# A change to a kernel

A Trainium2 kernel in Tile for eight cores. Each change is traced through the code before it is run; then its result is given, and at the end why.

## The inputs

From the reference program:

~~~python
D_MODEL = 2048
BATCH = 1
SEQ = 256
DEPTH = 1
D_FF = 5504
SSD_D_INNER = 2048
SSD_HEAD_DIM = 64
SSD_HEADS = SSD_D_INNER // SSD_HEAD_DIM
SSD_GROUPS = 4
SSD_HEADS_PER_GROUP = SSD_HEADS // SSD_GROUPS
SSD_STATE = 128
SSD_CONV = 4
SSD_CHUNK = 128
SSD_CONV_DIM = SSD_D_INNER + 2 * SSD_GROUPS * SSD_STATE
S5_WIDTH = 1024
S5_GROUP_SIZE = 16
S5_GROUPS = S5_WIDTH // S5_GROUP_SIZE
S5_STATE = 64
OFF_XBC = SSD_D_INNER
OFF_DT = OFF_XBC + SSD_CONV_DIM
OFF_U = OFF_DT + SSD_HEADS
OFF_GATES = OFF_U + S5_WIDTH
IN_COLS = OFF_GATES + 2 * D_MODEL
N_ADA = 9
EPS = 1e-6
kernel_name = "hybrid_ssd_s5_gated_macaron_block"
~~~

The reference program's inputs, by name, type and shape, before any split over the cores:

~~~text
x: bfloat16 [1, 256, 2048]
c: bfloat16 [1, 2048]
w_ada: bfloat16 [1, 2048, 18432]
b_ada: bfloat16 [1, 18432]
norm_ffn1: bfloat16 [1, 2048]
w_ffn1_in: bfloat16 [1, 2048, 11008]
w_ffn1_out: bfloat16 [1, 5504, 2048]
norm_mix: bfloat16 [1, 2048]
w_in: bfloat16 [1, 2048, 10272]
conv_w: bfloat16 [1, 4, 3072]
conv_b: bfloat16 [1, 3072]
dt_bias: bfloat16 [1, 32]
a_log: bfloat16 [1, 32]
d_ssd: bfloat16 [1, 32]
ssd_norm_w: bfloat16 [1, 2048]
w_a_proj: bfloat16 [1, 2048, 2048]
s5_lambda_re: bfloat16 [1, 64, 64]
s5_lambda_im: bfloat16 [1, 64, 64]
s5_b_re: bfloat16 [1, 64, 64, 16]
s5_b_im: bfloat16 [1, 64, 64, 16]
s5_c_re: bfloat16 [1, 64, 16, 64]
s5_c_im: bfloat16 [1, 64, 16, 64]
s5_d: bfloat16 [1, 64, 16]
s5_log_dt: bfloat16 [1, 64]
w_b_glu: bfloat16 [1, 1024, 4096]
w_out: bfloat16 [1, 2048, 2048]
norm_ffn2: bfloat16 [1, 2048]
w_ffn2_in: bfloat16 [1, 2048, 11008]
w_ffn2_out: bfloat16 [1, 5504, 2048]
norm_final: bfloat16 [2048]
~~~

## The kernel

This version passes the check below. Parts that the changes do not touch are left out, as marked.

~~~python
import math
from concourse import mybir
import concourse.bass as bass
import concourse.tile as tile
BF = mybir.dt.bfloat16
F32 = mybir.dt.float32
HF = mybir.dt.float16
I32 = mybir.dt.int32
AF = mybir.ActivationFunctionType
ALU = mybir.AluOpType
AX = ("core_a", "core_b", "hbm")
D = 2048
FF = 5504
FL = 688
FP = 704
EPS = 1e-6
OFF_XBC = 2048
OFF_DT = 5120
OFF_U = 5152
OFF_G = 6176
MAGIC = 12582912.0
TWO_PI = 6.2831850
HID_S = 1.0 / 64
SND_S = 1.0 / 16
XG_S = 1.0 / 16
DEPTH = 3
def input_shard_spec():
    return {
        "w_ffn1_out": (None, AX, None),
        "w_ffn2_out": (None, AX, None),
        "w_a_proj": (None, None, AX),
        "w_out": (None, None, AX),
        "norm_ffn1": (None, AX),
        "norm_mix": (None, AX),
        "norm_ffn2": (None, AX),
        "norm_final": (AX,),
        "ssd_norm_w": (None, AX),
        "dt_bias": (None, AX),
        "a_log": (None, AX),
        "d_ssd": (None, AX),
        "s5_lambda_re": (None, AX, None),
        "s5_lambda_im": (None, AX, None),
        "s5_b_re": (None, AX, None, None),
        "s5_b_im": (None, AX, None, None),
        "s5_c_re": (None, AX, None, None),
        "s5_c_im": (None, AX, None, None),
        "s5_d": (None, AX, None),
        "s5_log_dt": (None, AX),
    }
def kernel(tc, ins, outs):
    nc = tc.nc
    out = outs[0]
    V, S, G, T = nc.vector, nc.scalar, nc.gpsimd, nc.tensor
    pid = nc.partition_id()
    pid_g = pid // 2
    def spdma(o, i):
        return nc.sync.dma_start(out=o, in_=i)
    big = []
    gate = [None]
    def wdma(o, i, after=None):
        d = nc.sync.dma_start(out=o, in_=i)
        if len(big) >= DEPTH:
            tc.add_manual_dep(d.ins, big[-DEPTH].ins.name,
                              mybir.DependencyInfo(mybir.DependencyClass.Sync, mybir.DependencyReason.DATA),
                              reason="bounded queue")
        if gate[0] is not None:
            tc.add_manual_dep(d.ins, gate[0].ins.name,
                              mybir.DependencyInfo(mybir.DependencyClass.Sync, mybir.DependencyReason.DATA),
                              reason="leave the queues to an exchange")
            gate[0] = None
        big.append(d)
        return d
# ... lines 73 to 79 left out
    ):
        def tmp(shape, dt, name, tag="tmp", bufs=5):
            return act.tile(shape, dt, name=name, tag=tag, bufs=bufs)
        def small(shape, dt, name):
            return cst.tile(shape, dt, name=name)
        def acc(name, shape=(128, 512), dt=F32):
            return psp.tile(list(shape), dt, name=name, tag="acc", bufs=5)
        def msc(name, shape=(128, 512), dt=F32):
            return psp.tile(list(shape), dt, name=name, tag="msc", bufs=3)
        RS = rcv.tile([128, 8, 2, 256], HF, name="RS")
        R1 = rcv.tile([128, 8, 2, 258], HF, name="R1")
        R2 = rcv.tile([128, 8, 2, 258], HF, name="R2")
        mods1 = rcv.tile([128, 8, 4], F32, name="mods1")
        ssg = [rcv.tile([128, 8, 2], F32, name=f"ssg{i}") for i in range(4)]
# ... lines 94 to 99 left out
        with coll as cc:
            sem_i = [0]
            def bcast(o, i, acq=None, **pat):
                s = cc.sems[sem_i[0]]
                sem_i[0] += 1
                inc = cc.remote_dma_broadcast_einops(o, i, remote_sem=s, **pat)
                cc.wait_inc(s, 16, acquire=[o if acq is None else acq])
            ident = small([128, 128], BF, "ident")
            ones_bf = small([128, 128], BF, "ones_bf")
# ... lines 109 to 130 left out
            def load_ada(m):
                ts_ = []
                for q in range(2):
                    t = wts.tile([128, 8, 256], BF, name=f"ada{m}_{q}", tag="ada", bufs=4)
                    for e in range(2):
                        wdma(t[:, 4 * e:4 * e + 4, :],
                             wadav[:, 8 * q + 4 * e:8 * q + 4 * e + 4, bass.ds(pid * 256 + 2048 * m, 256)])
                    ts_.append(t)
                return ts_
            def load_ffn_in(w, nm, hook=None):
                return list(load_ffn_in_gen(w, nm, hook))
            def load_ffn_in_gen(w, nm, hook=None):
                wv = w[0].rearrange("(k p) c -> p k c", p=128)
                for q in range(4):
                    t = wts.tile([128, 4, 1440], BF, name=f"{nm}_{q}", tag="big", bufs=6)
                    for e in range(2):
                        for ab in range(2):
                            wdma(t[:, 2 * e:2 * e + 2, 752 * ab:752 * ab + FL],
                                 wv[:, 4 * q + 2 * e:4 * q + 2 * e + 2, bass.ds(pid * FL + FF * ab, FL)])
                            if hook:
                                hook()
                    yield t
            def pad_ffn_in(ts_):
                for t in ts_:
                    tc.keep_in_program_order(V.memset(t[:, :, FL:FP], 0.0))
                    tc.keep_in_program_order(V.tensor_copy(t[:, :, 704:752], t[:, :, 1392:1440]))
            def load_ffn_out(w, nm):
                t = wts.tile([128, 6, 2048], BF, name=nm, tag="outw", bufs=1)
                if nm == "wo1":
                    G.memset(t[:, 5, :], 0.0)
                wv = w[0, 0:640, :].rearrange("(k p) c -> p k c", p=128)
                for q in range(5):
                    for e in range(2):
                        wdma(t[:, q, 1024 * e:1024 * e + 1024], wv[:, q, 1024 * e:1024 * e + 1024])
                wdma(t[0:48, 5, :], w[0, 640:688, :])
                if nm == "wo2":
                    wdma(t[48:128, 5, :], w[0, 560:640, :])
                return t
# ... lines 169 to 175 left out
            pend = []
            def prow(key, n, src):
                rowsB[key] = cur[0]
                pend.append((prB[cur[0]:cur[0] + n, :], src))
                cur[0] += n
# ... lines 181 to 215 left out
            def hook():
                for _ in range(2):
                    nxt = next(pend_i, None)
                    if nxt is not None:
                        spdma(*nxt)
# ... lines 221 to 229 left out
            def ada_mod(m):
                ps = msc(f"psm{m}", (128, 2))
                for h in range(2):
                    for k in range(16):
                        mv = T.matmul(ps[:, h:h + 1], lhsT=wada[m][k // 8][:, k % 8, 128 * h:128 * h + 128],
                                 rhs=c_act[:, k:k + 1], start=(k == 0), stop=(k == 15))
                        if h == 0 and k == 0:
                            tc.keep_in_program_order(mv)
                for h in range(2):
                    V.tensor_tensor(out=modc[:, m, h:h + 1], in0=ps[:, h:h + 1],
                                    in1=colA[:, 16 + 9 * h + m:17 + 9 * h + m], op=ALU.add)
            def gain(name, norm_col, m):
                g = small([128, 2], F32, name)
                V.scalar_tensor_tensor(out=g[:], in0=modc[:, m, :], scalar=1.0, in1=norm_col,
                                       op0=ALU.add, op1=ALU.mult)
                return g
            def ffn1_in(h, w_in, hid):
                V.memset(hid[:, 5, :], 0.0)
                pss = [(acc if j < 5 else msc)(f"pf1_{j}", (128, 2, 256)) for j in range(6)]
                def group(j, q):
                    for ab in range(2 if j < 5 else 1):
                        c0 = 752 * ab + 128 * j
                        for k in range(4 * q, 4 * q + 4):
                            T.matmul(pss[j][:, ab, :], lhsT=w_in[q][:, k % 4, c0:c0 + 128], rhs=h[:, k, :],
                                     start=(k == 0 and ab == 0), stop=(k == 15), skip_group_check=True)
                for q in range(3):
                    for j in range(5):
                        group(j, q)
                    yield
                for j in range(6):
                    if j == 5:
                        pad_ffn_in(w_in)
                        for q in range(3):
                            group(j, q)
                    group(j, 3)
                    sa = tmp([128, 256], F32, f"sa1_{j}", tag="sa", bufs=3)
                    if j < 5:
                        S.activation(out=sa[:], in_=pss[j][:, 0, :], func=AF.Silu)
                        V.scalar_tensor_tensor(out=hid[:, j, :], in0=pss[j][:, 1, :], scalar=HID_S, in1=sa[:],
                                               op0=ALU.mult, op1=ALU.mult)
                    else:
                        S.activation(out=sa[64:112, :], in_=pss[j][0:48, 0, :], func=AF.Silu)
                        V.scalar_tensor_tensor(out=hid[0:48, j, :], in0=pss[j][64:112, 0, :], scalar=HID_S,
                                               in1=sa[64:112, :], op0=ALU.mult, op1=ALU.mult)
                yield
            ssx = small([128, 2], F32, "ssx")
            junk = [tmp([128, 2048], BF, f"junk{i}") for i in range(2)]
            S.activation(out=junk[0][:], in_=xt[0][:], func=AF.Square, accum_out=ssx[:, 0:1])
            V.scalar_tensor_tensor(out=junk[1][:], in0=xt[1][:], scalar=1.0, in1=xt[1][:],
                                   op0=ALU.mult, op1=ALU.mult, accum_out=ssx[:, 1:2])
            rsx = small([128, 2], F32, "rsx")
            V.tensor_scalar(out=rsx[:], in0=ssx[:], scalar1=1.0 / D, scalar2=EPS, op0=ALU.mult, op1=ALU.add)
            G.tensor_tensor(out=rsx[:], in0=rsx[:], in1=mhalf[:, 0:2], op=ALU.pow)
            xh = [tmp([128, 2048], HF, f"xh{i}") for i in range(2)]
            for i in range(2):
                V.tensor_scalar(out=xh[i][:], in0=xt[i][:], scalar1=rsx[:, i:i + 1], scalar2=None, op0=ALU.mult)
            xnT = [tmp([128, 8, 256], HF, f"xnT{i}") for i in range(2)]
            for q in range(4):
                ps = acc(f"psx{q}", (128, 4, 256), HF)
                for kk in range(4):
                    for i in range(2):
                        k = 4 * q + kk
                        T.transpose(ps[:, kk, 128 * i:128 * i + 128], xh[i][:, 128 * k:128 * k + 128], ident_h[:])
                dst = xnT[q // 2][:, 4 * (q % 2):4 * (q % 2) + 4, :]
                if q % 2 == 0:
                    S.copy(out=dst, in_=ps[:])
                else:
                    V.tensor_copy(dst, ps[:])
            ada_mod(1)
            ada_mod(0)
            mine1 = small([128, 4], F32, "mine1")
            V.scalar_tensor_tensor(out=mine1[:, 0:2], in0=modc[:, 1, :], scalar=1.0, in1=colA[:, 34:36],
                                   op0=ALU.add, op1=ALU.mult)
            V.tensor_copy(mine1[:, 2:4], modc[:, 0, :])
            bcast(mods1[:], mine1[:], repeat="R p f -> S p R f")
            h1 = act.tile([128, 16, 256], HF, name="h1", tag="h", bufs=1)
            for k in range(16):
                r, h = k // 2, k % 2
                if h == 0:
                    V.tensor_scalar(out=h1[:, k, :], in0=xnT[k // 8][:, k % 8, :], scalar1=mods1[:, r, h:h + 1],
                                    scalar2=mods1[:, r, 2 + h:3 + h], op0=ALU.mult, op1=ALU.add)
                else:
                    S.activation(out=h1[:, k, :], in_=xnT[k // 8][:, k % 8, :], func=AF.Identity,
                                 scale=mods1[:, r, h:h + 1], bias=mods1[:, r, 2 + h:3 + h])
            hid1 = act.tile([128, 6, 256], HF, name="hid1", tag="hid", bufs=1)
            f1 = ffn1_in(h1, wf1, hid1)
            next(f1)
            xres = act.tile([128, 2, 256], F32, name="xres", tag="xf", bufs=2)
            psr = acc("psr", (128, 2, 256), BF)
            for h in range(2):
                for i in range(2):
                    T.transpose(psr[:, h, 128 * i:128 * i + 128], xsl[:, i, 128 * h:128 * h + 128], ident[:])
            V.tensor_copy(xres[:], psr[:])
            psB = msc("psB", (128, 50), BF)
            T.transpose(psB[:, 0:nB], prB[0:nB, :], ident[0:nB, 0:nB])
            colB = small([128, 50], F32, "colB")
            V.tensor_copy(colB[:, 0:nB], psB[:, 0:nB])
            def cB(key, n=1):
                return colB[:, rowsB[key]:rowsB[key] + n]
            s5r = tmp([4, 3, 128], F32, "s5r")
# ... lines 330 to 348 left out
            def s4(name):
                return small([128, 4], F32, name)
            def tt(o, a, b, op):
                V.tensor_tensor(out=o, in0=a, in1=b, op=op)
            def ts(o, a, s1, s2, o0, o1):
                V.tensor_scalar(out=o, in0=a, scalar1=s1, scalar2=s2, op0=o0, op1=o1)
            def wrap(o, a, scratch):
                ts(scratch, a, MAGIC, -MAGIC, ALU.add, ALU.add)
                tt(o, a, scratch, ALU.subtract)
# ... lines 358 to 453 left out
            KORD = [2 * r + hf for hf in range(2) for r in range(8)]
            def ffn2_tools(R, w_in):
                pf = {}
                def part(j, ab, half):
                    if half == 0:
                        pf[j, ab] = acc(f"pf2_{j}{ab}", (128, 257))
                    c0 = 752 * ab + 128 * j
                    for r in range(8):
                        k = 2 * r + half
                        T.matmul(pf[j, ab][:], lhsT=w_in[k // 4][:, k % 4, c0:c0 + 128], rhs=R[:, r, half, 0:257],
                                 start=(half == 0 and r == 0), stop=(half == 1 and r == 7))
                return pf, part
            EARLY = [(0, 0), (0, 1), (1, 0), (1, 1), (2, 0)]
            def ffn2_in(pf, part, rs_fn, w_in):
                hid = act.tile([128, 6, 256], HF, name="hid2", tag="hid", bufs=1)
# ... lines 469 to 503 left out
                return hid
            def ffn_out(tag, hid, w_out, fill=None):
                for half in range(2):
                    snd = tmp([128, 8, 256], HF, f"snd{tag}{half}")
                    pos = [acc(f"po{tag}{half}{s2}", (128, 2, 256)) for s2 in range(4)]
                    def mm(s2, e, j):
                        c0 = 256 * (2 * s2 + e) + 128 * half
                        T.matmul(pos[s2][:, e, :], lhsT=w_out[:, j, c0:c0 + 128], rhs=hid[:, j, :],
                                 start=(j == 0 and e == 0), stop=(j == 5), skip_group_check=True)
# ... lines 513 to 529 left out
                def sum_half(half):
                    ps = msc(f"pr{tag}{half}", (128, 256))
                    for r in range(8):
                        T.matmul(ps[:], lhsT=ident_h[:], rhs=RS[:, r, half, :], start=(r == 0), stop=(r == 7))
                    return ps
                return sum_half
            hg = small([128, 2], F32, "hg1")
            def fill_a():
                ada_mod(2)
                V.tensor_scalar(out=hg[:], in0=modc[:, 2, :], scalar1=0.5 / SND_S, scalar2=None, op0=ALU.mult)
# ... lines 540 to 542 left out
            wi = [wts.tile([128, 4, 1440], BF, name=f"wi_{q}", tag="big", bufs=6) for q in range(4)]
            wiv = ins["w_in"][0].rearrange("(k p) c -> p k c", p=128)
            CU, CB, CC, CX, CDT, CZ, CGA, CGB = 0, 128, 256, 384, 640, 672, 928, 1184
# ... lines 546 to 555 left out
            def load_wi(lo, hi):
                for dst, src, n in segs[lo:hi]:
                    for q in range(4):
                        wdma(wi[q][:, :, dst:dst + n], wiv[:, 4 * q:4 * q + 4, bass.ds(src, n)])
# ... lines 560 to 566 left out
            def fill1(half):
                if half == 0:
                    ada_mod(3)
            sum1 = ffn_out("1", hid1, wo1, fill1)
            def ss_cols(tag, sq):
                ps = msc(f"pss{tag}", (128, 2))
                for t in range(2):
                    for half in range(2):
                        T.matmul(ps[:, t:t + 1], lhsT=sq[:, half, 128 * t:128 * t + 128], rhs=ones_bf[:, 0:1],
                                 start=(half == 0), stop=(half == 1))
                col = small([128, 2], F32, f"ssc{tag}")
                V.tensor_copy(col[:], ps[:])
                return col
            def resid(tag, sum_half, gcol, xprev, gnext, m=None, sg=None, R=None, between=None):
                xnew = act.tile([128, 2, 256], F32, name=f"x{tag}", tag="xf", bufs=2)
                xg = act.tile([128, 2, 258], HF, name=f"xg{tag}", tag="xg", bufs=3)
                sq = act.tile([128, 2, 256], BF, name=f"sq{tag}", tag="xg", bufs=3)
# ... lines 584 to 612 left out
                def rs_fn():
                    ps = msc(f"psn{tag}", (128, 256))
                    for t in range(2):
                        T.matmul(ps[:, 128 * t:128 * t + 128], lhsT=ones_f[:], rhs=dg[:, t, :], start=True, stop=True)
                    rst = act.tile([128, 256], F32, name=f"rst{tag}", tag="f1k", bufs=2)
                    V.tensor_copy(rst[:], ps[:])
                    return rst
                return xnew, rs_fn
            G2 = gain("G2", cB("nmix", 2), 4)
            V.tensor_scalar(out=G2[:], in0=G2[:], scalar1=XG_S, scalar2=None, op0=ALU.mult)
            PROJ = [CU, CB, CC, CDT, CX, CX + 128, CZ, CZ + 128, CGA, CGA + 128, CGB, CGB + 128]
            pj = {}
            def proj_part(c0, half):
                m = 4 if c0 == CDT else 128
                if half == 0:
                    pj[c0] = acc(f"pj{c0}", (128, 257))
                for r in range(8):
                    k = 2 * r + half
                    mm = T.matmul(pj[c0][0:m, :], lhsT=wi[k // 4][:, k % 4, c0:c0 + m], rhs=R1[:, r, half, 0:257],
                                  start=(half == 0 and r == 0), stop=(half == 1 and r == 7))
                    if c0 == CU and half == 1 and r == 0:
                        gate[0] = mm
            def proj_first():
                for c0 in PROJ[0:5]:
                    proj_part(c0, 0)
            x1, rs2 = resid("1", sum1, hg, xres, G2, 3, ssg[0], R1, proj_first)
            rst2 = []
# ... lines 640 to 644 left out
            mixw = wts.tile([128, 12288], BF, name="mixw", tag="outw", bufs=1)
# ... lines 646 to 657 left out
                    wdma(t[:, 4 * e:4 * e + 4, :], tv[:, 4 * e:4 * e + 4, :])
            for m in (5, 6):
                wada[m] = load_ada(m)
            def inproj(name, c0, m=128):
                if c0 not in pj:
                    proj_part(c0, 0)
                    proj_part(c0, 1)
                ps = pj[c0]
                t = tmp([128, 256], F32, "t" + name, tag="ta", bufs=2)
                bi = tmp([128, 2], F32, "bi" + name, tag="bi", bufs=3)
                V.tensor_copy(bi[0:m, 0:1], ps[0:m, 256:257])
                V.tensor_tensor(out=t[0:m, :], in0=ps[0:m, 0:256], in1=rst2[0][0:m, :], op=ALU.mult)
                return t, bi
            tu, bi = inproj("psu", CU)
            mixb = act.tile([128, 4096], BF, name="mixb", tag="h", bufs=1)
            uT = mixb[:, 2432:2688]
            S.activation(out=uT[:], in_=tu[:], func=AF.Identity, bias=bi[:, 0:1])
            bu = tmp([128, 2, 4, 256], BF, "bu")
            for q in range(2):
                for jj in range(2):
                    ps = msc(f"psbu{q}{jj}", (128, 2, 256))
                    for e in range(2):
                        T.matmul(ps[:, e, :], lhsT=bT[:, q, 2 * jj + e, :], rhs=uT[:], start=True, stop=True)
                    S.copy(out=bu[:, q, 2 * jj:2 * jj + 2, :], in_=ps[:])
            win = tmp([128, 2, 4, 256], BF, "win")
            wt = tmp([128, 2, 4, 256], BF, "wt")
            wsc, st, s2_ = bu, win, wt
            def scan(q, j):
                V.tensor_tensor_scan(out=wsc[:, q, j, :], data0=mg[:, j:j + 1].broadcast_to([128, 256]),
                                     data1=win[:, q, j, :], initial=0.0, op0=ALU.mult, op1=ALU.add)
            s5_steps = [
                lambda: tt(win[:, 0], bu[:, 0], cosT[:], ALU.mult),
                lambda: tt(wt[:, 0], bu[:, 1], sinT[:], ALU.mult),
                lambda: tt(win[:, 0], win[:, 0], wt[:, 0], ALU.add),
                lambda: tt(win[:, 1], bu[:, 1], cosT[:], ALU.mult),
                lambda: tt(wt[:, 1], bu[:, 0], sinT[:], ALU.mult),
                lambda: tt(win[:, 1], win[:, 1], wt[:, 1], ALU.subtract),
            ]
            s5_steps += [lambda q=q, j=j: scan(q, j) for q in range(2) for j in range(4)]
            s5_steps += [
                lambda: tt(st[:, 0], wsc[:, 0], cosT[:], ALU.mult),
                lambda: tt(s2_[:, 0], wsc[:, 1], sinT[:], ALU.mult),
                lambda: tt(st[:, 0], st[:, 0], s2_[:, 0], ALU.subtract),
                lambda: tt(st[:, 1], wsc[:, 0], sinT[:], ALU.mult),
                lambda: tt(s2_[:, 1], wsc[:, 1], cosT[:], ALU.mult),
                lambda: tt(st[:, 1], st[:, 1], s2_[:, 1], ALU.add),
            ]
            s5_it = iter(s5_steps)
            def s5_go(n):
                for _ in range(n):
                    f = next(s5_it, None)
                    if f is None:
                        return
                    f()
            xpad = tmp([128, 4, 259], BF, "xpad")
            V.memset(xpad[:, :, 0:3], 0.0)
            xc = mixb[:, 0:1024].rearrange("p (i f) -> p i f", i=4)
            def conv(i, dg, bias):
                ps = msc(f"pcv{i}", (128, 256))
                for t in range(4):
                    T.matmul(ps[:], lhsT=diag[:, 4 * dg + t, :], rhs=xpad[:, i, t:t + 256], start=(t == 0), stop=(t == 3))
                S.activation(out=xc[:, i, :], in_=ps[:], func=AF.Silu, bias=bias)
            for i, (c0, dg, key) in enumerate(((CB, 2, "cbB"), (CC, 3, "cbC"), (CX, 0, "cb0"), (CX + 128, 1, "cb1"))):
                t, bi = inproj(f"psx_{i}", c0)
                S.activation(out=xpad[:, i, 3:259], in_=t[:], func=AF.Identity, bias=bi[:, 0:1])
                conv(i, dg, cB(key))
                s5_go(3)
            td, bid = inproj("psd", CDT, 4)
            V.tensor_tensor(out=bid[0:4, 1:2], in0=bid[0:4, 0:1], in1=dtbf[:], op=ALU.add)
            BT, CT = xc[:, 0, :], xc[:, 1, :]
            dtv = small([4, 256], F32, "dtv")
            S.activation(out=dtv[:], in_=td[0:4, :], func=AF.Softplus, bias=bid[0:4, 1:2])
            dav = act.tile([4, 256], F32, name="dav", tag="f1k", bufs=2)
            V.tensor_scalar(out=dav[:], in0=dtv[:], scalar1=aneg[:], scalar2=None, op0=ALU.mult)
            csv = small([4, 256], F32, "csv")
            V.tensor_tensor_scan(out=csv[:], data0=ones_f[0:4, 0:1].broadcast_to([4, 256]), data1=dav[:], initial=0.0, op0=ALU.mult, op1=ALU.add)
            psT = msc("psT", (128, 4, 4))
            for c in range(2):
                T.transpose(psT[:, c, :], csv[:, 128 * c:128 * c + 128], ident_f[0:4, 0:4])
                T.transpose(psT[:, 2 + c, :], dtv[:, 128 * c:128 * c + 128], ident_f[0:4, 0:4])
            ctc = small([128, 4, 4], F32, "ctc")
            V.tensor_copy(ctc[:], psT[:])
            zs = mixb[:, 1024:1536].rearrange("p (i f) -> p i f", i=2)
            for i in range(2):
                t, bi = inproj(f"psz{i}", CZ + 128 * i)
                S.activation(out=zs[:, i, :], in_=t[:], func=AF.Silu, bias=bi[:, 0:1])
            s5_go(4)
            psCB = msc("psCB", (128, 384))
            T.matmul(psCB[:, 0:256], lhsT=BT[:, 0:128], rhs=CT[:, 0:256], start=True, stop=True)
            T.matmul(psCB[:, 256:384], lhsT=BT[:, 128:256], rhs=CT[:, 128:256], start=True, stop=True)
            cbm = mixb[:, 2048:2432]
            V.tensor_tensor(out=cbm[:], in0=psCB[:], in1=maskf[:], op=ALU.mult)
            psXT = msc("psXT", (128, 2, 256), BF)
            for c in range(2):
                for i in range(2):
                    T.transpose(psXT[:, c, 128 * i:128 * i + 128], xc[:, 2 + i, 128 * c:128 * c + 128], ident[:])
            xdt = mixb[:, 1536:2048].rearrange("p (c h d) -> p c h d", c=2, h=4)
            for c in range(2):
                V.tensor_tensor(out=xdt[:, c], in0=psXT[:, c, :].rearrange("p (h d) -> p h d", h=4),
                                in1=ctc[:, 2 + c, :].unsqueeze(2).broadcast_to([128, 4, 64]), op=ALU.mult)
            Mt = []
            for hp in range(2):
                psS = msc(f"psS{hp}", (128, 2, 256))
                E = tmp([128, 2, 384], F32, f"E{hp}")
                for e in range(2):
                    hh = 2 * hp + e
                    T.matmul(psS[:, e, :], lhsT=ident_f[0:4, hh:hh + 1].broadcast_to([4, 128]), rhs=csv[:], start=True, stop=True)
                    V.tensor_scalar(out=E[:, e, 0:256], in0=psS[:, e, :], scalar1=ctc[:, 0, hh:hh + 1], scalar2=0.0,
                                    op0=ALU.subtract, op1=ALU.min)
                    V.tensor_scalar(out=E[:, e, 256:384], in0=psS[:, e, 128:256], scalar1=ctc[:, 1, hh:hh + 1],
                                    scalar2=0.0, op0=ALU.subtract, op1=ALU.min)
                dec = tmp([128, 2, 384], BF, f"dec{hp}")
                S.activation(out=dec[:], in_=E[:], func=AF.Exp)
                V.tensor_tensor(out=dec[:], in0=dec[:], in1=cbm[:].unsqueeze(1).broadcast_to([128, 2, 384]), op=ALU.mult)
                Mt.append(dec)
            s5_go(2)
            yw = small([128, 2, 256], BF, "yw")
            ysq = act.tile([128, 2, 256], BF, name="ysq", tag="xg", bufs=3)
            yv = act.tile([128, 2, 256], F32, name="yv", tag="f2k", bufs=1)
            for i in range(2):
                psY = msc(f"psY{i}", (128, 256))
                for e in range(2):
                    hh = 2 * i + e
                    o = psY[64 * e:64 * e + 64, :]
                    T.matmul(o, lhsT=xdt[:, 0, hh, :], rhs=Mt[i][:, e, 0:256], start=True, stop=False)
                    T.matmul(o[:, 128:256], lhsT=xdt[:, 1, hh, :], rhs=Mt[i][:, e, 256:384], start=False, stop=True)
                V.scalar_tensor_tensor(out=yv[:, i, :], in0=xc[:, 2 + i, :], scalar=dcol[:, i:i + 1], in1=psY[:],
                                       op0=ALU.mult, op1=ALU.add)
                V.tensor_tensor(out=yv[:, i, :], in0=yv[:, i, :], in1=zs[:, i, :], op=ALU.mult)
                S.activation(out=yw[:, i, :], in_=yv[:, i, :], func=AF.Copy, scale=cB("ssdn", 2)[:, i:i + 1])
                V.tensor_tensor(out=ysq[:, i, :], in0=yv[:, i, :], in1=yv[:, i, :], op=ALU.mult)
                bcast(R2[:, :, i, 0:256].bitcast(BF), yw[:, i, :], repeat="R p f -> S p R f")
            colz = ss_cols("z", ysq)
            bcast(ssg[2][:], colz[:], repeat="R p f -> S p R f")
            s5_go(100)
            psyb = msc("psyb", (128, 256))
            for q in range(2):
                for j in range(4):
                    T.matmul(psyb[:], lhsT=cT[:, q, j, :], rhs=st[:, q, j, :], start=(q == 0 and j == 0),
                             stop=(q == 1 and j == 3))
            ybv = act.tile([128, 256], F32, name="ybv", tag="f1k", bufs=2)
            V.scalar_tensor_tensor(out=ybv[:], in0=uT[:], scalar=cB("s5d"), in1=psyb[:], op0=ALU.mult, op1=ALU.add)
            gb = small([128, 256], HF, "gb")
            S.activation(out=gb[:], in_=ybv[:], func=AF.Gelu_apprx_tanh)
            gbr = RS[:, :, 0, :]
            bcast(gbr, gb[:], repeat="R p f -> S p R f")
            gt = small([128, 2, 2, 256], BF, "gt")
            for ab, c0 in ((0, CGA), (1, CGB)):
                for i in range(2):
                    t, bi = inproj(f"psg{ab}{i}", c0 + 128 * i)
                    V.tensor_scalar(out=bi[:, 1:2], in0=bi[:, 0:1], scalar1=0.5, scalar2=None, op0=ALU.mult)
                    S.activation(out=gt[:, ab, i, :], in_=t[:], func=AF.Tanh, scale=0.5, bias=bi[:, 1:2])
            wf2 += list(wf2g)
            qb = small([128, 2, 256], BF, "qb")
            for i in range(2):
                ps = acc(f"pgl{i}", (128, 2, 256))
                for ab in range(2):
                    for k in range(8):
# ... lines 816 to 828 left out
            V.tensor_scalar(out=rgc[:], in0=rgc[:], scalar1=1.0 / 512, scalar2=EPS, op0=ALU.mult, op1=ALU.add)
            rgp = small([128, 8], F32, "rgp")
            G.tensor_tensor(out=rgp[:], in0=rgc[:].rearrange("p t g -> p (t g)"), in1=mhalf[:], op=ALU.pow)
            psGT = msc("psGT", (8, 128))
            tc.keep_in_program_order(T.transpose(psGT[:], rgp[:], ident_f[:]))
            rgr = small([8, 128], F32, "rgr")
            V.tensor_copy(rgr[:], psGT[:])
            rgb = tmp([128, 4, 256], BF, "rgb")
            for gp in range(2):
# ... lines 838 to 844 left out
            yn = act.tile([128, 16, 256], HF, name="yn", tag="h", bufs=1)
# ... lines 846 to 851 left out
            m1 = act.tile([128, 2, 256], F32, name="m1", tag="f2k", bufs=1)
# ... lines 853 to 860 left out
            def sum2(i):
                ps = msc(f"pwo{i}", (128, 256))
                for k in KORD:
                    T.matmul(ps[:], lhsT=wo[:, k, 128 * i:128 * i + 128], rhs=R1[:, k // 2, k % 2, 0:256],
                             start=(k == 0), stop=(k == 15))
                return ps
# ... lines 867 to 870 left out
            def ffn2_first():
                for j, ab in EARLY:
                    part(j, ab, 0)
# ... lines 874 to 906 left out
~~~

## The check

Each version is built for the chip and then run in the instruction-level simulator with its race detector on. The run must end, and the outputs must be finite and agree with the reference within bounds. A version can fail by a data race, a semaphore race, a deadlock, NaN or inf, wrong values, a read of memory that it has not written, or a refusal by the build. The simulator fills memory that was never written with NaN and refuses most reads of bytes that still belong to an earlier tile. Tile gives a tile its slot at its first write; tiles of one tag take their slots in the order in which the code first writes them, while other ready work may be reordered; a deadlock over slots is found when the kernel is built.

## Change 1, to the kernel above

~~~diff
--- before.py
+++ after.py
@@ -24,6 +24,14 @@
 SND_S = 1.0 / 16
 XG_S = 1.0 / 16
 DEPTH = 3
+class InOrder:
+    def __init__(self, tc, eng):
+        self.tc, self.eng = tc, eng
+    def __getattr__(self, name):
+        f = getattr(self.eng, name)
+        def call(*args, **kwargs):
+            return self.tc.keep_in_program_order(f(*args, **kwargs))
+        return call
 def input_shard_spec():
     return {
         "w_ffn1_out": (None, AX, None),
@@ -50,15 +58,16 @@
 def kernel(tc, ins, outs):
     nc = tc.nc
     out = outs[0]
-    V, S, G, T = nc.vector, nc.scalar, nc.gpsimd, nc.tensor
+    V, S, G, T = (InOrder(tc, e) for e in (nc.vector, nc.scalar, nc.gpsimd, nc.tensor))
+    Q = InOrder(tc, nc.sync)
     pid = nc.partition_id()
     pid_g = pid // 2
     def spdma(o, i):
-        return nc.sync.dma_start(out=o, in_=i)
+        return Q.dma_start(out=o, in_=i)
     big = []
     gate = [None]
     def wdma(o, i, after=None):
-        d = nc.sync.dma_start(out=o, in_=i)
+        d = Q.dma_start(out=o, in_=i)
         if len(big) >= DEPTH:
             tc.add_manual_dep(d.ins, big[-DEPTH].ins.name,
                               mybir.DependencyInfo(mybir.DependencyClass.Sync, mybir.DependencyReason.DATA),
@@ -152,8 +161,8 @@
                     yield t
             def pad_ffn_in(ts_):
                 for t in ts_:
-                    tc.keep_in_program_order(V.memset(t[:, :, FL:FP], 0.0))
-                    tc.keep_in_program_order(V.tensor_copy(t[:, :, 704:752], t[:, :, 1392:1440]))
+                    V.memset(t[:, :, FL:FP], 0.0)
+                    V.tensor_copy(t[:, :, 704:752], t[:, :, 1392:1440])
             def load_ffn_out(w, nm):
                 t = wts.tile([128, 6, 2048], BF, name=nm, tag="outw", bufs=1)
                 if nm == "wo1":
@@ -231,10 +240,8 @@
                 ps = msc(f"psm{m}", (128, 2))
                 for h in range(2):
                     for k in range(16):
-                        mv = T.matmul(ps[:, h:h + 1], lhsT=wada[m][k // 8][:, k % 8, 128 * h:128 * h + 128],
+                        T.matmul(ps[:, h:h + 1], lhsT=wada[m][k // 8][:, k % 8, 128 * h:128 * h + 128],
                                  rhs=c_act[:, k:k + 1], start=(k == 0), stop=(k == 15))
-                        if h == 0 and k == 0:
-                            tc.keep_in_program_order(mv)
                 for h in range(2):
                     V.tensor_tensor(out=modc[:, m, h:h + 1], in0=ps[:, h:h + 1],
                                     in1=colA[:, 16 + 9 * h + m:17 + 9 * h + m], op=ALU.add)
@@ -280,28 +287,33 @@
             rsx = small([128, 2], F32, "rsx")
             V.tensor_scalar(out=rsx[:], in0=ssx[:], scalar1=1.0 / D, scalar2=EPS, op0=ALU.mult, op1=ALU.add)
             G.tensor_tensor(out=rsx[:], in0=rsx[:], in1=mhalf[:, 0:2], op=ALU.pow)
-            xh = [tmp([128, 2048], HF, f"xh{i}") for i in range(2)]
+            dgx = tmp([128, 2, 128], HF, "dgx", tag="dg", bufs=1)
             for i in range(2):
-                V.tensor_scalar(out=xh[i][:], in0=xt[i][:], scalar1=rsx[:, i:i + 1], scalar2=None, op0=ALU.mult)
+                V.tensor_scalar(out=dgx[:, i, :], in0=ident_f[:], scalar1=rsx[:, i:i + 1], scalar2=None, op0=ALU.mult)
+            ada_mod(1)
             xnT = [tmp([128, 8, 256], HF, f"xnT{i}") for i in range(2)]
-            for q in range(4):
-                ps = acc(f"psx{q}", (128, 4, 256), HF)
-                for kk in range(4):
+            def x_part(q):
+                ps = acc(f"psx{q}", (128, 2, 256))
+                for kk in range(2):
                     for i in range(2):
-                        k = 4 * q + kk
-                        T.transpose(ps[:, kk, 128 * i:128 * i + 128], xh[i][:, 128 * k:128 * k + 128], ident_h[:])
-                dst = xnT[q // 2][:, 4 * (q % 2):4 * (q % 2) + 4, :]
+                        k = 2 * q + kk
+                        T.matmul(ps[:, kk, 128 * i:128 * i + 128], lhsT=xt[i][:, 128 * k:128 * k + 128],
+                                 rhs=dgx[:, i, :], start=True, stop=True)
+                dst = xnT[q // 4][:, 2 * (q % 4):2 * (q % 4) + 2, :]
                 if q % 2 == 0:
                     S.copy(out=dst, in_=ps[:])
                 else:
                     V.tensor_copy(dst, ps[:])
-            ada_mod(1)
+            for q in range(5):
+                x_part(q)
             ada_mod(0)
             mine1 = small([128, 4], F32, "mine1")
             V.scalar_tensor_tensor(out=mine1[:, 0:2], in0=modc[:, 1, :], scalar=1.0, in1=colA[:, 34:36],
                                    op0=ALU.add, op1=ALU.mult)
             V.tensor_copy(mine1[:, 2:4], modc[:, 0, :])
             bcast(mods1[:], mine1[:], repeat="R p f -> S p R f")
+            for q in range(5, 8):
+                x_part(q)
             h1 = act.tile([128, 16, 256], HF, name="h1", tag="h", bufs=1)
             for k in range(16):
                 r, h = k // 2, k % 2
@@ -620,7 +632,7 @@
                 return xnew, rs_fn
             G2 = gain("G2", cB("nmix", 2), 4)
             V.tensor_scalar(out=G2[:], in0=G2[:], scalar1=XG_S, scalar2=None, op0=ALU.mult)
-            PROJ = [CU, CB, CC, CDT, CX, CX + 128, CZ, CZ + 128, CGA, CGA + 128, CGB, CGB + 128]
+            PROJ = [CDT, CU, CB, CC, CX, CX + 128, CZ, CZ + 128, CGA, CGA + 128, CGB, CGB + 128]
             pj = {}
             def proj_part(c0, half):
                 m = 4 if c0 == CDT else 128
@@ -630,7 +642,7 @@
                     k = 2 * r + half
                     mm = T.matmul(pj[c0][0:m, :], lhsT=wi[k // 4][:, k % 4, c0:c0 + m], rhs=R1[:, r, half, 0:257],
                                   start=(half == 0 and r == 0), stop=(half == 1 and r == 7))
-                    if c0 == CU and half == 1 and r == 0:
+                    if c0 == CDT and half == 1 and r == 0:
                         gate[0] = mm
             def proj_first():
                 for c0 in PROJ[0:5]:
@@ -658,107 +670,109 @@
                     wdma(t[:, 4 * e:4 * e + 4, :], tv[:, 4 * e:4 * e + 4, :])
             for m in (5, 6):
                 wada[m] = load_ada(m)
-            def inproj(name, c0, m=128):
-                if c0 not in pj:
-                    proj_part(c0, 0)
-                    proj_part(c0, 1)
+            def evac(c0, m=128):
                 ps = pj[c0]
-                t = tmp([128, 256], F32, "t" + name, tag="ta", bufs=2)
-                bi = tmp([128, 2], F32, "bi" + name, tag="bi", bufs=3)
+                t = tmp([128, 256], F32, f"t{c0}", tag="ta", bufs=2)
+                bi = tmp([128, 2], F32, f"bi{c0}", tag="bi", bufs=3)
                 V.tensor_copy(bi[0:m, 0:1], ps[0:m, 256:257])
                 V.tensor_tensor(out=t[0:m, :], in0=ps[0:m, 0:256], in1=rst2[0][0:m, :], op=ALU.mult)
                 return t, bi
-            tu, bi = inproj("psu", CU)
+            def proj(c0):
+                proj_part(c0, 0)
+                proj_part(c0, 1)
             mixb = act.tile([128, 4096], BF, name="mixb", tag="h", bufs=1)
+            xc = mixb[:, 0:1024].rearrange("p (i f) -> p i f", i=4)
+            zs = mixb[:, 1024:1536].rearrange("p (i f) -> p i f", i=2)
+            xdt = mixb[:, 1536:2048].rearrange("p (c h d) -> p c h d", c=2, h=4)
+            cbm = mixb[:, 2048:2432]
             uT = mixb[:, 2432:2688]
-            S.activation(out=uT[:], in_=tu[:], func=AF.Identity, bias=bi[:, 0:1])
+            xpad = tmp([128, 4, 259], BF, "xpad")
             bu = tmp([128, 2, 4, 256], BF, "bu")
-            for q in range(2):
-                for jj in range(2):
-                    ps = msc(f"psbu{q}{jj}", (128, 2, 256))
-                    for e in range(2):
-                        T.matmul(ps[:, e, :], lhsT=bT[:, q, 2 * jj + e, :], rhs=uT[:], start=True, stop=True)
-                    S.copy(out=bu[:, q, 2 * jj:2 * jj + 2, :], in_=ps[:])
             win = tmp([128, 2, 4, 256], BF, "win")
             wt = tmp([128, 2, 4, 256], BF, "wt")
             wsc, st, s2_ = bu, win, wt
+            BT, CT = xc[:, 0, :], xc[:, 1, :]
+            def ev_pad(i, c0):
+                t, bi = evac(c0)
+                S.activation(out=xpad[:, i, 3:259], in_=t[:], func=AF.Identity, bias=bi[:, 0:1])
+            def conv(i, dg, key):
+                ps = msc(f"pcv{i}", (128, 256))
+                for t in range(4):
+                    T.matmul(ps[:], lhsT=diag[:, 4 * dg + t, :], rhs=xpad[:, i, t:t + 256], start=(t == 0), stop=(t == 3))
+                S.activation(out=xc[:, i, :], in_=ps[:], func=AF.Silu, bias=cB(key))
+            def ev_z(i):
+                t, bi = evac(CZ + 128 * i)
+                S.activation(out=zs[:, i, :], in_=t[:], func=AF.Silu, bias=bi[:, 0:1])
+            gt = small([128, 2, 2, 256], BF, "gt")
+            def ev_gate(ab, i):
+                t, bi = evac((CGA, CGB)[ab] + 128 * i)
+                V.tensor_scalar(out=bi[:, 1:2], in0=bi[:, 0:1], scalar1=0.5, scalar2=None, op0=ALU.mult)
+                S.activation(out=gt[:, ab, i, :], in_=t[:], func=AF.Tanh, scale=0.5, bias=bi[:, 1:2])
+            def bu_part(q, jj):
+                ps = msc(f"psbu{q}{jj}", (128, 2, 256))
+                for e in range(2):
+                    T.matmul(ps[:, e, :], lhsT=bT[:, q, 2 * jj + e, :], rhs=uT[:], start=True, stop=True)
+                S.copy(out=bu[:, q, 2 * jj:2 * jj + 2, :], in_=ps[:])
             def scan(q, j):
                 V.tensor_tensor_scan(out=wsc[:, q, j, :], data0=mg[:, j:j + 1].broadcast_to([128, 256]),
                                      data1=win[:, q, j, :], initial=0.0, op0=ALU.mult, op1=ALU.add)
-            s5_steps = [
-                lambda: tt(win[:, 0], bu[:, 0], cosT[:], ALU.mult),
-                lambda: tt(wt[:, 0], bu[:, 1], sinT[:], ALU.mult),
-                lambda: tt(win[:, 0], win[:, 0], wt[:, 0], ALU.add),
-                lambda: tt(win[:, 1], bu[:, 1], cosT[:], ALU.mult),
-                lambda: tt(wt[:, 1], bu[:, 0], sinT[:], ALU.mult),
-                lambda: tt(win[:, 1], win[:, 1], wt[:, 1], ALU.subtract),
-            ]
-            s5_steps += [lambda q=q, j=j: scan(q, j) for q in range(2) for j in range(4)]
-            s5_steps += [
-                lambda: tt(st[:, 0], wsc[:, 0], cosT[:], ALU.mult),
-                lambda: tt(s2_[:, 0], wsc[:, 1], sinT[:], ALU.mult),
-                lambda: tt(st[:, 0], st[:, 0], s2_[:, 0], ALU.subtract),
-                lambda: tt(st[:, 1], wsc[:, 0], sinT[:], ALU.mult),
-                lambda: tt(s2_[:, 1], wsc[:, 1], cosT[:], ALU.mult),
-                lambda: tt(st[:, 1], st[:, 1], s2_[:, 1], ALU.add),
-            ]
-            s5_it = iter(s5_steps)
-            def s5_go(n):
-                for _ in range(n):
-                    f = next(s5_it, None)
-                    if f is None:
-                        return
-                    f()
-            xpad = tmp([128, 4, 259], BF, "xpad")
             V.memset(xpad[:, :, 0:3], 0.0)
-            xc = mixb[:, 0:1024].rearrange("p (i f) -> p i f", i=4)
-            def conv(i, dg, bias):
-                ps = msc(f"pcv{i}", (128, 256))
-                for t in range(4):
-                    T.matmul(ps[:], lhsT=diag[:, 4 * dg + t, :], rhs=xpad[:, i, t:t + 256], start=(t == 0), stop=(t == 3))
-                S.activation(out=xc[:, i, :], in_=ps[:], func=AF.Silu, bias=bias)
-            for i, (c0, dg, key) in enumerate(((CB, 2, "cbB"), (CC, 3, "cbC"), (CX, 0, "cb0"), (CX + 128, 1, "cb1"))):
-                t, bi = inproj(f"psx_{i}", c0)
-                S.activation(out=xpad[:, i, 3:259], in_=t[:], func=AF.Identity, bias=bi[:, 0:1])
-                conv(i, dg, cB(key))
-                s5_go(3)
-            td, bid = inproj("psd", CDT, 4)
+            td, bid = evac(CDT, 4)
             V.tensor_tensor(out=bid[0:4, 1:2], in0=bid[0:4, 0:1], in1=dtbf[:], op=ALU.add)
-            BT, CT = xc[:, 0, :], xc[:, 1, :]
             dtv = small([4, 256], F32, "dtv")
             S.activation(out=dtv[:], in_=td[0:4, :], func=AF.Softplus, bias=bid[0:4, 1:2])
+            tu, biu = evac(CU)
+            S.activation(out=uT[:], in_=tu[:], func=AF.Identity, bias=biu[:, 0:1])
+            proj(CX + 128)
+            ev_pad(0, CB)
+            for q in range(2):
+                for jj in range(2):
+                    bu_part(q, jj)
+            ev_pad(1, CC)
             dav = act.tile([4, 256], F32, name="dav", tag="f1k", bufs=2)
             V.tensor_scalar(out=dav[:], in0=dtv[:], scalar1=aneg[:], scalar2=None, op0=ALU.mult)
             csv = small([4, 256], F32, "csv")
-            V.tensor_tensor_scan(out=csv[:], data0=ones_f[0:4, 0:1].broadcast_to([4, 256]), data1=dav[:], initial=0.0, op0=ALU.mult, op1=ALU.add)
+            V.tensor_tensor_scan(out=csv[:], data0=ones_f[0:4, 0:1].broadcast_to([4, 256]), data1=dav[:], initial=0.0,
+                                 op0=ALU.mult, op1=ALU.add)
+            ev_pad(2, CX)
+            proj(CZ)
+            conv(0, 2, "cbB")
+            conv(1, 3, "cbC")
+            conv(2, 0, "cb0")
+            ev_pad(3, CX + 128)
+            tt(win[:, 0], bu[:, 0], cosT[:], ALU.mult)
+            G.tensor_tensor(out=wt[:, 1], in0=bu[:, 0], in1=sinT[:], op=ALU.mult)
+            tt(wt[:, 0], bu[:, 1], sinT[:], ALU.mult)
             psT = msc("psT", (128, 4, 4))
             for c in range(2):
                 T.transpose(psT[:, c, :], csv[:, 128 * c:128 * c + 128], ident_f[0:4, 0:4])
                 T.transpose(psT[:, 2 + c, :], dtv[:, 128 * c:128 * c + 128], ident_f[0:4, 0:4])
             ctc = small([128, 4, 4], F32, "ctc")
             V.tensor_copy(ctc[:], psT[:])
-            zs = mixb[:, 1024:1536].rearrange("p (i f) -> p i f", i=2)
-            for i in range(2):
-                t, bi = inproj(f"psz{i}", CZ + 128 * i)
-                S.activation(out=zs[:, i, :], in_=t[:], func=AF.Silu, bias=bi[:, 0:1])
-            s5_go(4)
+            proj(CZ + 128)
+            conv(3, 1, "cb1")
+            tt(win[:, 0], win[:, 0], wt[:, 0], ALU.add)
+            tt(win[:, 1], bu[:, 1], cosT[:], ALU.mult)
+            ev_z(0)
+            for j in range(2):
+                scan(0, j)
             psCB = msc("psCB", (128, 384))
             T.matmul(psCB[:, 0:256], lhsT=BT[:, 0:128], rhs=CT[:, 0:256], start=True, stop=True)
             T.matmul(psCB[:, 256:384], lhsT=BT[:, 128:256], rhs=CT[:, 128:256], start=True, stop=True)
-            cbm = mixb[:, 2048:2432]
             V.tensor_tensor(out=cbm[:], in0=psCB[:], in1=maskf[:], op=ALU.mult)
+            proj(CGA)
+            ev_z(1)
             psXT = msc("psXT", (128, 2, 256), BF)
             for c in range(2):
                 for i in range(2):
                     T.transpose(psXT[:, c, 128 * i:128 * i + 128], xc[:, 2 + i, 128 * c:128 * c + 128], ident[:])
-            xdt = mixb[:, 1536:2048].rearrange("p (c h d) -> p c h d", c=2, h=4)
             for c in range(2):
                 V.tensor_tensor(out=xdt[:, c], in0=psXT[:, c, :].rearrange("p (h d) -> p h d", h=4),
                                 in1=ctc[:, 2 + c, :].unsqueeze(2).broadcast_to([128, 4, 64]), op=ALU.mult)
-            Mt = []
-            for hp in range(2):
+            Ms = {}
+            def decay_part(hp):
                 psS = msc(f"psS{hp}", (128, 2, 256))
-                E = tmp([128, 2, 384], F32, f"E{hp}")
+                E = act.tile([128, 2, 384], F32, name=f"E{hp}", tag="hid", bufs=1)
                 for e in range(2):
                     hh = 2 * hp + e
                     T.matmul(psS[:, e, :], lhsT=ident_f[0:4, hh:hh + 1].broadcast_to([4, 128]), rhs=csv[:], start=True, stop=True)
@@ -766,30 +780,50 @@
                                     op0=ALU.subtract, op1=ALU.min)
                     V.tensor_scalar(out=E[:, e, 256:384], in0=psS[:, e, 128:256], scalar1=ctc[:, 1, hh:hh + 1],
                                     scalar2=0.0, op0=ALU.subtract, op1=ALU.min)
-                dec = tmp([128, 2, 384], BF, f"dec{hp}")
-                S.activation(out=dec[:], in_=E[:], func=AF.Exp)
-                V.tensor_tensor(out=dec[:], in0=dec[:], in1=cbm[:].unsqueeze(1).broadcast_to([128, 2, 384]), op=ALU.mult)
-                Mt.append(dec)
-            s5_go(2)
+                Ms[hp] = tmp([128, 2, 384], BF, f"dec{hp}")
+                S.activation(out=Ms[hp][:], in_=E[:], func=AF.Exp)
+            def decay_mul(hp):
+                V.tensor_tensor(out=Ms[hp][:], in0=Ms[hp][:], in1=cbm[:].unsqueeze(1).broadcast_to([128, 2, 384]), op=ALU.mult)
+            decay_part(0)
+            proj(CGA + 128)
+            tt(win[:, 1], win[:, 1], wt[:, 1], ALU.subtract)
+            decay_part(1)
+            for j in range(2, 4):
+                scan(0, j)
+            decay_mul(0)
             yw = small([128, 2, 256], BF, "yw")
             ysq = act.tile([128, 2, 256], BF, name="ysq", tag="xg", bufs=3)
             yv = act.tile([128, 2, 256], F32, name="yv", tag="f2k", bufs=1)
-            for i in range(2):
+            def y_part(i):
                 psY = msc(f"psY{i}", (128, 256))
                 for e in range(2):
                     hh = 2 * i + e
                     o = psY[64 * e:64 * e + 64, :]
-                    T.matmul(o, lhsT=xdt[:, 0, hh, :], rhs=Mt[i][:, e, 0:256], start=True, stop=False)
-                    T.matmul(o[:, 128:256], lhsT=xdt[:, 1, hh, :], rhs=Mt[i][:, e, 256:384], start=False, stop=True)
+                    T.matmul(o, lhsT=xdt[:, 0, hh, :], rhs=Ms[i][:, e, 0:256], start=True, stop=False)
+                    T.matmul(o[:, 128:256], lhsT=xdt[:, 1, hh, :], rhs=Ms[i][:, e, 256:384], start=False, stop=True)
                 V.scalar_tensor_tensor(out=yv[:, i, :], in0=xc[:, 2 + i, :], scalar=dcol[:, i:i + 1], in1=psY[:],
                                        op0=ALU.mult, op1=ALU.add)
                 V.tensor_tensor(out=yv[:, i, :], in0=yv[:, i, :], in1=zs[:, i, :], op=ALU.mult)
                 S.activation(out=yw[:, i, :], in_=yv[:, i, :], func=AF.Copy, scale=cB("ssdn", 2)[:, i:i + 1])
-                V.tensor_tensor(out=ysq[:, i, :], in0=yv[:, i, :], in1=yv[:, i, :], op=ALU.mult)
                 bcast(R2[:, :, i, 0:256].bitcast(BF), yw[:, i, :], repeat="R p f -> S p R f")
+                S.activation(out=ysq[:, i, :], in_=yv[:, i, :], func=AF.Square)
+            y_part(0)
+            ev_gate(0, 0)
+            decay_mul(1)
+            proj(CGB)
+            y_part(1)
+            for j in range(4):
+                scan(1, j)
+            ev_gate(0, 1)
             colz = ss_cols("z", ysq)
             bcast(ssg[2][:], colz[:], repeat="R p f -> S p R f")
-            s5_go(100)
+            proj(CGB + 128)
+            tt(st[:, 0], wsc[:, 0], cosT[:], ALU.mult)
+            tt(s2_[:, 0], wsc[:, 1], sinT[:], ALU.mult)
+            tt(st[:, 0], st[:, 0], s2_[:, 0], ALU.subtract)
+            tt(st[:, 1], wsc[:, 0], sinT[:], ALU.mult)
+            tt(s2_[:, 1], wsc[:, 1], cosT[:], ALU.mult)
+            tt(st[:, 1], st[:, 1], s2_[:, 1], ALU.add)
             psyb = msc("psyb", (128, 256))
             for q in range(2):
                 for j in range(4):
@@ -801,12 +835,8 @@
             S.activation(out=gb[:], in_=ybv[:], func=AF.Gelu_apprx_tanh)
             gbr = RS[:, :, 0, :]
             bcast(gbr, gb[:], repeat="R p f -> S p R f")
-            gt = small([128, 2, 2, 256], BF, "gt")
-            for ab, c0 in ((0, CGA), (1, CGB)):
-                for i in range(2):
-                    t, bi = inproj(f"psg{ab}{i}", c0 + 128 * i)
-                    V.tensor_scalar(out=bi[:, 1:2], in0=bi[:, 0:1], scalar1=0.5, scalar2=None, op0=ALU.mult)
-                    S.activation(out=gt[:, ab, i, :], in_=t[:], func=AF.Tanh, scale=0.5, bias=bi[:, 1:2])
+            ev_gate(1, 0)
+            ev_gate(1, 1)
             wf2 += list(wf2g)
             qb = small([128, 2, 256], BF, "qb")
             for i in range(2):
@@ -830,7 +860,7 @@
             rgp = small([128, 8], F32, "rgp")
             G.tensor_tensor(out=rgp[:], in0=rgc[:].rearrange("p t g -> p (t g)"), in1=mhalf[:], op=ALU.pow)
             psGT = msc("psGT", (8, 128))
-            tc.keep_in_program_order(T.transpose(psGT[:], rgp[:], ident_f[:]))
+            T.transpose(psGT[:], rgp[:], ident_f[:])
             rgr = small([8, 128], F32, "rgr")
             V.tensor_copy(rgr[:], psGT[:])
             rgb = tmp([128, 4, 256], BF, "rgb")
~~~

### Trace

1. Hunks in order.
- `class InOrder`: every call on a wrapped engine goes through `tc.keep_in_program_order`.
- `V, S, G, T` become wrapped. `Q` wraps `nc.sync` for `spdma` and `wdma`.
- `pad_ffn_in`, `ada_mod` and `psGT` drop their single pins.
- Input transpose: `xh` (tag tmp) goes. `dgx` (tag dg, bufs=1, [128,2,128] HF) comes, with eight `psx` tiles of tag acc (bufs=5, one bank each). `ada_mod(1)` moves ahead of them.
- `PROJ` now starts with `CDT`, and the gate matmul becomes CDT's.
- The mixer section is rewritten: `evac`/`proj`, tags ta (2), bi (3), acc (5), msc (3), tmp (5). `E{hp}` moves to tag hid (bufs=1). One S5 product moves to G.
- The gates' projections and two of the four gate evacuations move in among the mixer and y work. `ysq` moves to S.

2. What does the wrapper change? Before, T was pinned only for the first matmul of each `ada_mod` and for the `psGT` transpose, so other ready T work could move past a blocked instruction, the slot order within a tag apart. Now `return self.tc.keep_in_program_order(f(*args, **kwargs))` covers each T call. A T instruction that waits for a slot therefore holds back every later T instruction in the code. The thing to test in each section is whether a slot wait on T can only be met by later T work.

3. Input transpose. `dgx` is a diagonal of `rsx`, so `lhsT=xt[i][:, 128k:128k+128]` times `dgx[:, i, :]` gives x transposed and scaled by token. Four matmuls fill 2·256·4 = 2048 B, one bank, each with `start=True`. The Trainium skill's PSUM page says that such a start clears only status bits, over the bank, and keeps the data; no column here accumulates, so the four quarters stand. `ident_f` and `rsx` are the sources; `rsx` is written by the G pow just above.

4. Do eight `psx` tiles fit five acc slots with T in order? psx0 to psx4 take all five. psx5 needs psx0 back, which `S.copy` frees, and that copy is emitted before `ada_mod(0)` and needs only psx0's matmuls. psx6 needs psx1, freed by a V copy also emitted earlier. psx7 needs psx2, freed by S. Each release precedes its taker in the code. The `h1` instructions read `xnT`, whose copies empty psx5 to psx7. So at the `h1` stage acc can be fully released.

5. Next user of acc: `ffn1_in`. `pss = [(acc if j < 5 else msc)(...) for j in range(6)]` makes five acc tiles. `f1 = ffn1_in(h1, wf1, hid1)` then `next(f1)` runs the generator to its first `yield`: q=0, with `for j in range(5): group(j, q)`. First trip: j=0, ab=0, k=0 writes `pss[0][:, 0, :]`. Middle trip: j=2 writes `pss[2]`. Last trip: j=4, ab=1, k=3 writes `pss[4][:, 1, :]`. After it, five acc tiles have had their first write, so 5 of 5 slots are held.

6. When are those five released? Their only readers are in the second loop: `S.activation(out=sa[:], in_=pss[j][:, 0, :], func=AF.Silu)` and the `scalar_tensor_tensor` on `pss[j][:, 1, :]`. Both follow `group(j, 3)`, and q=1 and q=2 of the group come before that. All of this lies beyond the first `yield`. It is emitted only by later `next` calls on `f1`.

7. What is emitted right after `next(f1)`? The printed, contiguous lines are `xres = act.tile(...)`, `psr = acc("psr", (128, 2, 256), BF)`, and then `T.transpose(psr[:, h, 128 * i:128 * i + 128], xsl[:, i, ...], ident[:])`. No further `next(f1)` stands between. `psr` is a sixth acc tile; its first write is this transpose on T.

8. Can the transpose get a slot? It needs one of `pss[0..4]` released. The earliest, `pss[0]`, needs `group(0, 1)`, `group(0, 2)` and `group(0, 3)` on T, then S and V. These T matmuls are emitted after the transpose, and with the wrapper they may not go ahead of it. So transpose waits for release of `pss[0]`, release waits for `group(0, 3)`, and `group(0, 3)` waits for the transpose. The cycle closes.

9. Might something break the cycle? Tag msc is a separate set of slots, so its tiles give no acc slot. The older `psx` tiles are already counted as free in step 5; with any still held the case is worse. Before the change T's transpose was unpinned, so the scheduler could defer `psr` until the FFN1 groups had finished, since `xres` is first needed by the residual. That freedom is what the wrapper removes, and the diff does not touch `psr` or `f1`. The lines left out cannot emit T work between `next(f1)` and `psr`, as these lines are contiguous.

10. Remaining places, briefly. In the mixer, projections by index: CDT 0, CU 1, CB 2, CC 3, CX 4, CX+128 5, and on to CGB+128 at 11. Index n needs n−5 evacuated; CX+128 follows `evac(CDT, 4)`, and CGB+128 follows `ev_z(0)`. These close.

11. Tag tmp: xpad, bu, win, wt, dec0 are five; dec1 takes xpad's slot after `conv(3, 1, "cb1")`, emitted earlier. E in tag hid is 2·384·4 = 3072 B, equal to hid1's 6·256·2; E1 needs only `Exp` of E0 on S. `G.tensor_tensor` on `wt[:, 1]` has SBUF operands only, so G's lack of PSUM access is not touched. `scan(0, j)` overwrites `bu[:, 0, j]` after the two readers of `bu[:, 0]`; Tile orders the G reader.

12. f1k (bufs=2): rst1 is still read by `ev_gate(1, 1)` after `ybv` is written on V. With slots taken from a free pool, `ybv` takes dav's, free after the csv scan, so no second cycle is shown. The broadcasts keep their order, so the `sem_i` indices do not move.

13. Weighing. The cycle on tag acc at `psr` depends on no timing: five slots, five open accumulators, a sixth tile on the same engine pinned ahead of the matmuls that would finish them. It is met while the schedule is made, before anything runs. No other fault was found ahead of it. The forecast is a deadlock over slots, found by the build.

Verdict before the run: it deadlocks (chance of passing: 4 in 100).

### Result

The version deadlocked.

~~~text
concourse.bass_interp.DeadlockException: Deadlock detected!
Tile psr_421 (needed by I-422, InstMatmult from kernel.py::33) is waiting for a slot of tag 'acc' of pool 'ps' (bufs=5); all of that tag's slots are held by pf1_0_374, pf1_1_375, pf1_2_376, pf1_3_377, pf1_4_378.
If the tiles on a line above must be live at the same time, raise bufs= for their tag or give some of them another tag.
Core 0, ins I-423, InstMatmult from kernel.py::33 deadlocked waiting for instruction I-422, InstMatmult from kernel.py::33 to start in instruction I-423
Core 0, ins I-424, InstMatmult from kernel.py::33 deadlocked waiting for instruction I-422, InstMatmult from kernel.py::33 to start in instruction I-424
Core 0, ins I-426, InstTensorCopy from kernel.py::33 deadlocked waiting for instruction I-423, InstMatmult from kernels/tile_own
~~~

## Trying a fix

Steps 5 to 8 found it: I-422 is the first transpose into psr_421, the sixth acc tile, and pf1_0_374 to pf1_4_378 hold all five slots. InOrder on T set it off. The repair must give psr a slot owing nothing to later T work; tag msc has one.

~~~diff
--- before.py
+++ after.py
@@ -328,5 +328,5 @@
             next(f1)
             xres = act.tile([128, 2, 256], F32, name="xres", tag="xf", bufs=2)
-            psr = acc("psr", (128, 2, 256), BF)
+            psr = msc("psr", (128, 2, 256), BF)
             for h in range(2):
                 for i in range(2):
~~~

At psr the msc tiles psm1 and psm0 are read out by V instructions emitted earlier, and pf1_5 is first written only in the last part of f1. So psr gets a slot at once, and its 1024 bytes fit the bank. The copy to xres frees it; psB can use another slot meanwhile. PSUM stays at eight banks. The risk is a second cycle under the ordered engines, likely only in left-out lines between the steps of f1. Chance of passing: 82 in 100.

The patched version passed the check.

The pass confirms that moving `psr` to tag msc cures the fault, and that no second cycle stands in the left-out lines between the steps of `f1`; the patched version was not run on a chip. Nothing of the change is undone, and no order is added. It gives up one of three msc slots until the copy to `xres`. Moving the `psr` lines ahead of `next(f1)` is another place to mend, which no run tested.

## Why change 1 failed

Under a pinned engine order, where the first write of the tile that takes a slot is on the pinned engine, the work that releases the slot must need neither that first write nor anything on that engine that is emitted after it. The releasing instruction itself may stand later in the code, on another engine, as long as nothing it waits for, or stands behind in a pinned order, needs that first write or anything emitted after it on the first write's engine. The rule comes from the check's slot rules and from `keep_in_program_order` on every T call.

In the kernel before the change the same `psr` and `pss` lines stood, but few T instructions were pinned. Likely the scheduler let the matmuls pass the transposes.

On a chip. The build stops while the instructions are being ordered, so no program exists and nothing reaches a chip.

The trace in hindsight. The forecast was right, and steps 5 to 8 decided it. Step 12 rested on a premise that it did not check: "With slots taken from a free pool, `ybv` takes dav's". The patched version keeps those lines, so its pass settles that no deadlock arises there. It likewise settles that the acc rotation of steps 4 and 10 and the reuse of the tmp and hid slots in step 11 bring no deadlock. Step 9's account of the earlier kernel, that the scheduler could defer `psr`, is likely; neither run shows it. The trace named no second fault, and none showed.

To carry over. When a change pins a whole engine to program order, walk each slot tag in code order. For every tile beyond bufs that is first written on that engine, check that the instructions releasing an earlier one need neither that first write nor work on that engine that is emitted after it, especially across a generator's yield. Where other engines are pinned too, count what stands ahead of the releasing instruction on its own engine as work that it needs.
